# A change to a kernel

A Trainium2 kernel in raw Bass. Each change is traced through the code before it is run; then its result is given, and at the end why.

## The inputs

From the reference program:

~~~python
D_MODEL = 2048
BATCH = 1
SEQ = 512
DEPTH = 1
SB_HEADS = 8
SB_HEAD_DIM = 128
SB_WIDTH = SB_HEADS * SB_HEAD_DIM
SB_BLOCK = 128
HG_HEADS = 8
HG_KEY_DIM = 128
HG_VAL_DIM = 128
HG_K_WIDTH = HG_HEADS * HG_KEY_DIM
HG_V_WIDTH = HG_HEADS * HG_VAL_DIM
HG_CHUNK = 64
IN_COLS = 3 * SB_WIDTH + 2 * HG_K_WIDTH + 2 * HG_V_WIDTH + 2 * D_MODEL
D_FF = 5632
CONV_WIDTH = 3
EPS = 1e-6
kernel_name = "hybrid_stickbreaking_hgrn2_convffn"
_drawn_inputs = setup_inputs
def setup_inputs(seed: int = 0) -> dict:
    key = jax.random.key(seed)
    ks = jax.random.split(key, 16)
    f32 = jnp.float32
    nrm = lambda k, shape, s: jax.random.normal(k, shape, f32) * s
    return {
        "x": nrm(ks[0], (BATCH, SEQ, D_MODEL), 1.0),
        "g_mix": 1.0 + nrm(ks[1], (DEPTH, D_MODEL), 0.02),
        "w_in": nrm(ks[2], (DEPTH, D_MODEL, IN_COLS), D_MODEL ** -0.5),
        "g_q": 1.0 + nrm(ks[3], (DEPTH, SB_HEAD_DIM), 0.02),
        "g_k": 1.0 + nrm(ks[4], (DEPTH, SB_HEAD_DIM), 0.02),
        "lb_logits": nrm(ks[5], (DEPTH + 1, HG_K_WIDTH), 0.5),
        "g_hg_out": 1.0 + nrm(ks[6], (DEPTH, HG_VAL_DIM), 0.02),
        "p_a": nrm(ks[7], (DEPTH, SB_WIDTH, D_MODEL), SB_WIDTH ** -0.5),
        "p_b": nrm(ks[8], (DEPTH, HG_V_WIDTH, D_MODEL), HG_V_WIDTH ** -0.5),
        "w_o": nrm(ks[9], (DEPTH, D_MODEL, D_MODEL), D_MODEL ** -0.5),
        "g_ffn": 1.0 + nrm(ks[10], (DEPTH, D_MODEL), 0.02),
        "w_up": nrm(ks[11], (DEPTH, D_MODEL, 2 * D_FF), D_MODEL ** -0.5),
        "conv_w": nrm(ks[12], (DEPTH, CONV_WIDTH, 2 * D_FF), CONV_WIDTH ** -0.5),
        "conv_b": nrm(ks[13], (DEPTH, 2 * D_FF), 0.02),
        "w_down": nrm(ks[14], (DEPTH, D_FF, D_MODEL), D_FF ** -0.5),
    }
def setup_inputs(seed=0):
    import zlib
    import numpy as np
    out = dict(_drawn_inputs(seed))
    spreads = {}
    factors = {'g_mix': 4.102,
     'g_q': 28.393,
     'g_k': 26.674,
     'lb_logits': 2.908,
     'g_hg_out': 8.0,
     'g_ffn': 13.263,
     'conv_b': 13.085}
    for name, (base, spread) in spreads.items():
        noise = np.random.default_rng([zlib.crc32(name.encode()), seed]).standard_normal(out[name].shape)
        drawn = base * np.exp(spread * noise) if base else spread * noise
        out[name] = __import__('jax').numpy.asarray(drawn.astype(out[name].dtype))
    for name, factor in factors.items():
        out[name] = (out[name] * factor).astype(out[name].dtype)
    return out
~~~

## The kernel

This version passes the check below. Parts that the changes do not touch are left out, as marked.

~~~python
import numpy as np
import concourse.bass as bass
from concourse import mybir
F32 = mybir.dt.float32
F32R = mybir.dt.float32r
I32 = mybir.dt.int32
ALU = mybir.AluOpType
ACT = mybir.ActivationFunctionType
P = 128
SEQ = 512
DM = 2048
KT = DM // P
# ... lines 13 to 42 left out
KP = KT // 2
# ... lines 44 to 46 left out
WC = 7 * P
GROUPS_F = [[0, 1]] + [list(range(4 * g + 2, 4 * g + 6)) for g in range(10)] + [[FT - 2, FT - 1]]
STAGES, END_STAGES, END = 2, 8, 168
LAST = 2
# ... lines 51 to 57 left out
        slots += [("up", f, kp) for kp in range(KP)]
        if 2 <= f < 6:
            slots += [("down", [whole(c, 0), whole(c + 1, 0)]) for c in range(4 * (f - 2), 4 * (f - 1), 2)]
        elif f >= 6:
            slots += [("down", [whole(c, (f - 2) // 4)]) for c in range((f - 2) % 4 * 4, (f - 2) % 4 * 4 + 4)]
    def pair(c):
        nonlocal d
        d += 2
        return [("down", [(c, d - 2, GROUPS_F[10], True, False)]),
                ("down", [(c, d - 2, GROUPS_F[11], False, True), (c + 1, d - 1, GROUPS_F[11], True, False)]),
                ("down", [(c + 1, d - 1, GROUPS_F[10], False, True)])]
    slots += pair(8)
    slots += [("down", [whole(c, 11), whole(c + 1, 11)]) for c in range(0, 8, 2)]
    return slots + pair(10) + pair(12) + pair(14)
TABLE = feed_forward_slots()
SLOTS = len(TABLE)
# ... lines 74 to 79 stand in the diff
assert SLOTS == 528 and TABLE[LOOP0] == ("up", 6, 0) and TABLE[LOOP_END] == ("up", 38, 0)
DOWNS = sorted((d, c) for t in TABLE if t[0] == "down" for c, d, _, _, last in t[1] if last)
assert END == min(part[1] for t in TABLE[START_F[-1] + CYCLE:] for part in t[1])
assert [d for d, c in DOWNS] == list(range((len(GROUPS_F) - 1) * KT + 8))
S4, A12, A22, A11, S1, S3, S2 = range(7)
B21, B22, B11, T1, T3, T2, T4 = range(7)
PRODUCTS = [(A11, B11, 0, 0), (S2, T2, 0, 1), (A12, B21, 1, 0), (S4, B22, 1, 1),
            (A22, T4, 2, 0), (S1, T1, 2, 1), (S3, T3, 3, 0)]
DVE_STEPS4 = 7
TILES_G = HEADS * HEAD_TILES
TILES2 = TILES_G + GATES
TILES3 = TILES2 + 2 * KT
ROW = [0, 512, 896, 1152, 1280]
P_MIX, P_FFN, P_CONV = 0, KT, 2 * KT
P_LB0 = P_CONV + 2 * FT * 4
P_LB1 = P_LB0 + HEADS
P_GQ = P_LB1 + HEADS
P_GK, P_GH = P_GQ + 1, P_GQ + 2
# ... lines 98 to 105 stand in the diff
    def did(self, ins):
        ins.then_inc(self.sem, 1)
        self.n += 1
    def wait(self, back=0):
        self.eng.wait_ge(self.sem, self.base + (self.n - back))
def build_program(nc, x_t, wstream, wgates, wslots, wfirst, params, out_t):
    gates_dram = nc.dram_tensor("gates_scratch", (KT, 2, P, SEQ), F32, kind="Internal").ap()
    sums_dram = nc.dram_tensor("sums_scratch", (NGATE + NPRE, P, WC), F32, kind="Internal").ap()
    base = (nc.sbuf_base + 63) // 64 * 64
    T = SEQ * 4
    def sb(name, cols, at, dt=F32):
        return nc.alloc_sbuf_tensor_at(name, [P, cols], dt, offset=base + at)
    w_raw = [sb(f"w_raw{j}", UC, 8 * UC * j) for j in range(WSLOTS)]
    w_lo = [sb(f"w_lo{j}", UC, 8 * UC * j, F32R) for j in range(WSLOTS)]
    w_hi = [sb(f"w_hi{j}", UC, 8 * UC * j + 4 * UC, F32R) for j in range(WSLOTS)]
    R1 = 12 * WSLOTS * UC
# ... lines 122 to 219 left out
    sem = nc.alloc_semaphore
# ... lines 221 to 227 left out
    u_hi_ready, u_ready, x_sq_ready = sem("u_hi_ready"), sem("u_ready"), sem("x_sq_ready")
    sumsq_ready, rms_sum, rms_ms, rms_rs, rms_step = (
        sem(n) for n in ("sumsq_ready", "rms_sum", "rms_ms", "rms_rs", "rms_step"))
    lb_exp, lb_max = sem("lb_exp"), sem("lb_max")
    sq_hi_ready, sq_ready, ssq_done, ms_ready, rs_ready = (
        sem("sq_hi_ready"), sem("sq_ready"), sem("ssq_done"), sem("ms_ready"), sem("rs_ready"))
    qk_ready, vt_done, vt_ready = sem("qk_ready"), sem("vt_done"), sem("vt_ready")
    z_done, z_masked, log1p_ready, sp_ready = sem("z_done"), sem("z_masked"), sem("log1p_ready"), sem("sp_ready")
    sp_hi_ready, sp_lo_ready, c_done, prob_ready = (
        sem("sp_hi_ready"), sem("sp_lo_ready"), sem("c_done"), sem("prob_ready"))
    mix_done, sig_ready, silu_done = sem("mix_done"), sem("sig_ready"), sem("silu_done")
    xl_ready, lev_done, sel_ready, cross_ready = (
        sem("xl_ready"), sem("lev_done"), sem("sel_ready"), sem("cross_ready"))
    yb_ready = sem("yb_ready")
    prod_ready, prod_hi_ready, prod_lo_ready = sem("prod_ready"), sem("prod_hi_ready"), sem("prod_lo_ready")
# ... lines 243 to 249 stand in the diff
    gate_sig, m_raw_ready, m_hi_ready, m_ready = (
        sem("gate_sig"), sem("m_raw_ready"), sem("m_hi_ready"), sem("m_ready"))
    xr_in = [sem(f"xr_in{j}") for j in range(2)]
    h_stored = [sem(f"h_stored{j}") for j in range(2)]
    h_sq_ready, v_raw_ready, t_step, t_ready, v_hi_ready, v_ready = (
        sem("h_sq_ready"), sem("v_raw_ready"), sem("t_step"), sem("t_ready"), sem("v_hi_ready"), sem("v_ready"))
    w4_in = [sem(f"w4_in{j}") for j in range(RING)]
    w4_step, w4_sums, w4_hi_ready, w4_ready, slot_done = (
        sem("w4_step"), sem("w4_sums"), sem("w4_hi_ready"), sem("w4_ready"), sem("slot_done"))
    p1_ready, up_out, first_out, a_ready, dve4_step = (
        sem("p1_ready"), sem("up_out"), sem("first_out"), sem("a_ready"), sem("dve4_step"))
    pad_ready, conv_start, conv_ready, silu_ready = (
        sem("pad_ready"), sem("conv_start"), sem("conv_ready"), sem("silu_ready"))
    s_raw_ready, s_hi_ready, s_ready = sem("s_raw_ready"), sem("s_hi_ready"), sem("s_ready")
    down_out = sem("down_out")
# ... lines 265 to 277 left out
        at_ = LOOP0 + c
# ... lines 279 to 283 left out
    def summed(n):
        return isinstance(n, int) and n < NPRE
# ... lines 286 to 318 left out
    with nc.Block() as block:
        @block.sync
        def _(sp_):
            def load_unit(n, slot):
                sp_.dma_start(w_raw[slot][:, :], wstream[n, :, :]
                              if isinstance(n, int) else wstream[bass.ds(n, 1), :, :]
                              .rearrange("o p c -> (o p) c")).then_inc(w_in_slot[slot], 16)
            def load_slot(n, ring):
                sp_.dma_start(w4_raw[ring][:, 0:SC], wslots[n, :, :]
                              if isinstance(n, int) else wslots[bass.ds(n, 1), :, :]
                              .rearrange("o p c -> (o p) c")).then_inc(w4_in[ring], 16)
            XC = KT * SEQ // 8
            sp_.dma_start(par[:, :], params).then_inc(par_in, 16)
            load_unit(0, 0)
            for e in range(8):
                sp_.dma_start(x_in[:, e * XC:(e + 1) * XC], x_t[:, e * XC:(e + 1) * XC]).then_inc(x_arrived[e], 16)
                if e == 2:
                    load_unit(1, 1)
            load_unit(2, 2)
            load_unit(3, 3)
            with sp_.Fori(1, START_P // WSLOTS) as r:
# ... lines 340 to 346 stand in the diff
                if j % 2 == 0:
                    sp_.dma_start(w_raw[n % WSLOTS][:, 0:WC], sums_dram[j // 2, :, :]).then_inc(w_in_slot[n % WSLOTS], 16)
                else:
                    sp_.dma_start(w_raw[n % WSLOTS][:, 0:SC], wgates[j // 2, :, :]).then_inc(w_in_slot[n % WSLOTS], 16)
            with sp_.Fori(START2 // WSLOTS, START4 // WSLOTS) as r:
# ... lines 352 to 358 stand in the diff
                else:
                    sp_.wait_ge(slot_done, n - RING + 1)
                sp_.dma_start(w4_raw[n % RING][:, :], sums_dram[NGATE + n, :, :]).then_inc(w4_in[n % RING], 16)
            with sp_.Fori(NPRE // RING, SLOTS // RING) as r:
                for ring in range(RING):
                    sp_.wait_ge(slot_done, r * RING + (ring + 1 - RING))
                    load_slot(r * RING + ring, ring)
            _, c = DOWNS[-LAST]
            d = max(d for d, c_ in DOWNS[:-LAST] if c_ >= c)
            for e in range(d + 1 - STAGES, d + 1):
                _, done, value = stage_of(e)
                sp_.wait_ge(done, value)
            sp_.wait_ge(slot_done, SLOTS - RING)
            sp_.dma_start(part_sum[:, :], out_t[:, c * SEQ:]).then_inc(part_sum_in, 16)
            sp_.wait_ge(last_ready, 1)
            sp_.dma_start(out_t[:, c * SEQ:(c + 1) * SEQ], last_out[:, 0:SEQ]).then_inc(last_stored, 16)
            for half in range(2):
                at_ = SEQ + HALF * half
                sp_.wait_ge(last_ready, 2 + half)
                sp_.dma_start(out_t[:, c * SEQ + at_:c * SEQ + at_ + HALF],
                              last_out[:, at_:at_ + HALF]).then_inc(last_stored, 16)
            sp_.wait_ge(last_stored, 16 * 3)
        @block.gpsimd
        def _(pool):
# ... lines 383 to 390 left out
            step(pool.memset(nmask[:, :], MASKED))
            step(pool.affine_select(out=ident[:, :], in_=ones[:, :], compare_op=ALU.is_equal, fill=0.0,
                                    base=0, pattern=[[-1, P]], channel_multiplier=1))
            step(pool.affine_select(out=ntri[:, :], in_=nones[:, :], compare_op=ALU.is_ge, fill=0.0,
                                    base=0, pattern=[[-1, P]], channel_multiplier=1))
            step(pool.affine_select(out=nmask[:, :], in_=nmask[:, :], compare_op=ALU.is_ge, fill=0.0,
                                    base=0, pattern=[[-1, P]], channel_multiplier=1))
            for L in range(LEVELS):
                m, g = 1 << L, 64 >> L
                mv = lmask[:, L * 64:(L + 1) * 64].rearrange("p (j r) -> p j r", j=g)
                ov = ones[:, 0:64].rearrange("p (j r) -> p j r", j=g)
                step(pool.affine_select(out=mv, in_=ov, compare_op=ALU.is_ge, fill=0.0,
                                        base=0, pattern=[[-2 * m, g], [0, m]], channel_multiplier=1))
                step(pool.affine_select(out=mv, in_=mv, compare_op=ALU.is_ge, fill=0.0,
                                        base=m - 1, pattern=[[2 * m, g], [0, m]], channel_multiplier=-1))
# ... lines 406 to 423 stand in the diff
                    pool.wait_ge(unit_done, WSLOTS + turn * HEAD_UNITS + 10)
                for stage_ in range(3, -1, -1):
                    if 0 <= turn - stage_ < batches:
                        first_sums(stage_, turn - stage_)
            def load_gates(c, j):
                src = gates_dram[c, :, :, :] if isinstance(c, int) else \
                    gates_dram[bass.ds(c, 1), :, :, :].rearrange("o a p c -> (o a) p c")
                pool.dma_start(g_in[j][:, :].rearrange("p (a c) -> p a c", a=2),
                               src.rearrange("a p c -> p a c")).then_inc(gate_in[j], 16)
            for g in range(GATES):
                if g == GATES - 2:
                    for j in range(2):
                        pool.wait_ge(gate_stored[j], 16 * 2)
                    pool.wait_ge(unit_done, gate_unit(GATE_PAIRS - 1) - 1)
                    for j in range(2):
# ... lines 439 to 463 left out
            for d, c in DOWNS[:-LAST]:
                buf, done, _ = stage_of(d)
                pool.wait_ge(down_out, GROUP + d + 1)
                pool.dma_start(out_t[:, c * SEQ:(c + 1) * SEQ], buf[:, :], accum_op=ALU.add).then_inc(done, 16)
                while seen < (d if d < END else d - END_STAGES + 2):
                    _, done, value = stage_of(seen)
                    pool.wait_ge(done, value)
                    pool.sem_inc(stage_free, 1)
                    seen += 1
            for d in range(seen, len(DOWNS) - LAST):
                _, done, value = stage_of(d)
                pool.wait_ge(done, value)
        @block.scalar
        def _(act):
# ... lines 478 to 517 left out
            def inv_sqrt_start(ready, value, done):
# ... lines 519 to 521 left out
                act.activation(rs[:, :], rs[:, :], ACT.Exp, scale=-0.5).then_inc(done, 1)
# ... lines 523 to 526 left out
            def head_steps(i, hh, p):
                def per(a, b):
                    return i * (HEADS_PER_BODY * a) + (hh * a + b)
# ... lines 530 to 571 left out
                        ins = act.activation(S[:, b * SEQ + b * P:(b + 1) * SEQ], Z[b][:, b * P:SEQ], ACT.Exp)
                    ins.then_inc(prob_ready, 1)
                    tile_ready(3)
                    act.activation(pre[:, :], pre[:, :], ACT.Sigmoid).then_inc(sig_ready, 1)
                    tile_ready(4)
                    act.activation(rs[:, :], qn[:, :], ACT.Sigmoid).then_inc(sig_ready, 1)
                if p == 10 + 3 * late:
                    act.wait_ge(mix_done, per(2, 1))
                    act.activation(cols(y_raw, per(1, 0)), misc_a[:, :], ACT.Copy).then_inc(act_step, 1)
                    steps.n += 1
                if p == 12 + late:
                    act.wait_ge(vt_done, per(2, 2))
                    act.activation(v_tok[:, :], misc_b[:, :], ACT.Copy).then_inc(vt_ready, 1)
                    act.wait_ge(prod_ready, per(2, 2))
                    act.activation(prod_hi[:, :], prod[:, :], ACT.Copy).then_inc(prod_hi_ready, 1)
                if p == 13 + late:
# ... lines 588 to 605 stand in the diff
                    for p in range(HEAD_UNITS):
                        split_ahead(0, i, BODY1, hh * HEAD_UNITS + p)
                        if not (isinstance(i, int) and hh == 0):
                            head_steps(i, hh - 1, HEAD_UNITS + p)
                        head_steps(i, hh, p)
            phase1_body(0)
            first = steps.n
            with act.Fori(1, HEADS // HEADS_PER_BODY) as i:
                steps.base, steps.n = (i - 1) * ACT_STEPS1, first
                phase1_body(i)
                assert steps.n == first + ACT_STEPS1, steps.n - first
            steps.base, steps.n = 0, first + (HEADS // HEADS_PER_BODY - 1) * ACT_STEPS1
            def gate_hi(j):
                n = START_P + j
                if j % 2 == 0:
                    act.wait_ge(w_in_slot[n % WSLOTS], 16 * (n // WSLOTS + 1))
# ... lines 622 to 630 left out
            def high_sums(kp):
                act.wait_ge(gt_ready, kp + 1)
                act.activation(t_hi[kp][:, :], t_raw[:, :], ACT.Copy).then_inc(t_hi_ready, 1)
# ... lines 634 to 640 left out
                act.activation(y_hi[:, c * YC:(c + 1) * YC], y_raw[:, c * YC:(c + 1) * YC],
                               ACT.Copy).then_inc(y_hi_ready, 1)
            for u in range(2 * GATE_TILES):
                if u + LEAD < 2 * GATE_TILES:
                    split_ahead(START_G, 0, 0, u)
                else:
                    gate_hi(u + LEAD - 2 * GATE_TILES)
                if u == 0:
                    load_tables(EXP_LN_SET)
                head_steps(HEADS // HEADS_PER_BODY, -1, HEAD_UNITS + u)
                if u in T_UNITS:
                    high_sums(T_UNITS.index(u))
            for j in range(PAIR_SLOTS):
                if j > 0 and j % KP == 0:
                    gate_p1(j // KP - 1)
                if j + LEAD < PAIR_SLOTS:
# ... lines 657 to 662 stand in the diff
            load_tables(SIGMOID_SET)
            with act.Fori(0, KT // 2) as i:
                for c in range(2):
                    for p in range(2):
                        split_ahead(START2, i, 2 * 2, 2 * c + p)
                        if p == 0:
                            act.wait_ge(gate_in[c], i * 16 + 16)
                            act.activation(g_in[c][:, :], g_in[c][:, :], ACT.Sigmoid).then_inc(gate_sig, 1)
                        if p == 1:
                            act.wait_ge(m_raw_ready, i * 2 + (c + 1))
                            act.activation(cols(m_hi, i * 2 + c), cols(m_raw, i * 2 + c),
                                           ACT.Copy).then_inc(m_hi_ready, 1)
            def tile3(c):
                i = c // 2
                act.wait_ge(tile_out, 2 + TILES3 + c + 1)
                if c % 2 == 0 and i >= 3:
# ... lines 679 to 745 left out
            def position(n):
# ... lines 747 to 798 left out
                if f == FT - 1:
# ... lines 800 to 808 left out
                    if q > CYCLE:
                        for c, d, _, _, last in TABLE[n - 1][1]:
# ... lines 811 to 820 left out
        def _(dve):
# ... lines 822 to 859 left out
            steps.did(dve.tensor_tensor(x_sq[:, 0:XC], x_sq[:, 0:XC], x_sq[:, XC:2 * XC], ALU.add))
            split_lo(3, 3)
            dve.wait_ge(x_sq_ready, 4)
            steps.did(dve.tensor_tensor(x_sq[:, 2 * XC:3 * XC], x_sq[:, 2 * XC:3 * XC],
                                        x_sq[:, 3 * XC:4 * XC], ALU.add))
            split_lo(4, 0)
            steps.wait()
            steps.did(dve.tensor_tensor(x_sq[:, 0:XC], x_sq[:, 0:XC], x_sq[:, 2 * XC:3 * XC], ALU.add))
            steps.wait()
            steps.did(dve.tensor_tensor(x_sq[:, 0:XC // 2], x_sq[:, 0:XC // 2], x_sq[:, XC // 2:XC], ALU.add))
            steps.wait()
            dve.tensor_tensor(sq[:, :], x_sq[:, 0:SEQ], x_sq[:, SEQ:2 * SEQ], ALU.add).then_inc(sumsq_ready, 1)
            dve.wait_ge(lb_exp, 1)
            steps.did(dve.tensor_tensor(lb[:, 2 * HEADS:3 * HEADS], lb[:, 0:HEADS], lb[:, HEADS:2 * HEADS], ALU.add))
# ... lines 874 to 878 left out
            steps.did(dve.tensor_scalar(lb[:, HEADS:2 * HEADS], lb[:, 0:HEADS], -1.0, 1.0, ALU.mult, ALU.add))
            STEPS0 = steps.n
            def mean_square(psum, width, done):
                dve.tensor_scalar(ms[:, :], psum[:, :], 1.0 / width, EPS, ALU.mult, ALU.add).then_inc(done, 1)
            def newton(st, out):
# ... lines 884 to 887 left out
                st.did(dve.tensor_scalar(tmp[:, :], tmp[:, :], -0.5, 1.5, ALU.mult, ALU.add))
# ... lines 889 to 918 left out
            def select(rnd):
                for L in ROUND[rnd]:
                    m, g = 1 << L, 64 >> L
                    zb, at_ = LEVEL_AT[L]
                    mask = lmask[:, L * 64:(L + 1) * 64].rearrange("p (j r) -> p j r", j=g) \
                        .bitcast(I32).unsqueeze(1).broadcast_to((P, NB, g, m))
                    data = Z[zb][:, at_:at_ + 256].rearrange("p (b j r) -> p b j r", b=NB, j=g)
                    ins = dve.copy_predicated(diagonal(m), mask, data)
                    if rnd == 0 or L != ROUND[rnd][-1]:
                        steps.did(ins)
                        steps.wait()
                        dve.memset(wait_cell[:, :], 0.0)
                if rnd == 0:
                    mask = ident[:, :].bitcast(I32).unsqueeze(1).broadcast_to((P, NB, P))
                    ins = dve.copy_predicated(diagonal(0), mask,
                                              Z[2][:, :].rearrange("p (b t) -> p b t", b=NB))
                ins.then_inc(sel_ready, 1)
            def head_steps(i, hh, p):
                def per(a, b):
                    return i * (HEADS_PER_BODY * a) + (hh * a + b)
# ... lines 939 to 971 left out
                if p in SUMSQ[late]:
                    k = SUMSQ[late][p]
# ... lines 974 to 984 left out
                if p == 6 + 3 * late:
                    dve.wait_ge(z_done, per(1, 1))
                    for b in range(NB):
                        ins = dve.tensor_tensor(Z[b][:, b * P:(b + 1) * P], Z[b][:, b * P:(b + 1) * P],
                                                mask[:, :], ALU.add)
                    ins.then_inc(z_masked, 1)
                if p == 7 + 3 * late:
# ... lines 992 to 994 left out
                    for b in range(NB):
                        ins = dve.scalar_tensor_tensor(out=sp[:, ROW[b]:ROW[b + 1]], in0=Z[b][:, b * P:SEQ],
                                                       scalar=0.0, in1=za[:, ROW[b]:ROW[b + 1]],
                                                       op0=ALU.max, op1=ALU.add)
# ... lines 999 to 1006 left out
                if p == 10 + 2 * late:
                    dve.wait_ge(sig_ready, per(3, 1))
                    steps.did(dve.tensor_scalar(pre[:, :], pre[:, :], col(lb, per(1, HEADS)),
                                                col(lb, per(1, 0)), ALU.mult, ALU.add))
# ... lines 1011 to 1013 left out
                    steps.did(dve.tensor_scalar(kn[:, :], pre[:, :], -1.0, 1.0, ALU.mult, ALU.add))
                    steps.wait()
                    dve.wait_ge(silu_done, per(2, 1))
                if p == 11 + late:
                    take(5, v_in[:, :])
                    dve.tensor_tensor(prod[:, 0:SEQ], qn[:, :], kn[:, :], ALU.mult).then_inc(prod_ready, 1)
                    level(0)
                    level(1)
                if p == 12 + late:
                    dve.wait_ge(prod_hi_ready, per(1, 1))
                    dve.tensor_tensor(prod_lo[:, :], prod[:, :], prod_hi[:, :].bitcast(F32),
                                      ALU.subtract).then_inc(prod_lo_ready, 1)
                    level(2)
                    level(3)
                    dve.sem_inc(xl_ready, 1)
                if p == 13 + late:
                    take(6, og[:, :])
# ... lines 1031 to 1041 stand in the diff
                    steps.did(dve.tensor_tensor(cq[:, 0:P], qn[:, P:2 * P], pre[:, P:2 * P], ALU.mult))
                    steps.did(dve.tensor_tensor(kc[:, 0:3 * P], kn[:, 0:3 * P], suf[:, 0:3 * P], ALU.mult))
                    steps.wait(2)
                    steps.did(dve.tensor_scalar(cq[:, 4 * P:5 * P], cq[:, 5 * P:6 * P],
                                                pre[:, 3 * P - 1:3 * P], None, ALU.mult))
                    steps.did(dve.tensor_scalar(cq[:, P:2 * P], cq[:, 3 * P:4 * P],
                                                pre[:, 2 * P - 1:2 * P], None, ALU.mult))
# ... lines 1049 to 1061 stand in the diff
                    dve.wait_ge(silu_done, per(2, 2))
                    dve.tensor_tensor(yb, yb, og[:, :], ALU.mult).then_inc(yb_ready, 1)
            def phase1_body(i):
                for hh in range(HEADS_PER_BODY):
                    for p in range(HEAD_UNITS):
                        split_ahead(0, i, BODY1, hh * HEAD_UNITS + p)
                        if not (isinstance(i, int) and hh == 0):
                            head_steps(i, hh - 1, HEAD_UNITS + p)
                        head_steps(i, hh, p)
            phase1_body(0)
            first = steps.n
            with dve.Fori(1, HEADS // HEADS_PER_BODY) as i:
                steps.base, steps.n = (i - 1) * DVE_STEPS1, first
                phase1_body(i)
                assert steps.n == first + DVE_STEPS1, steps.n - first
            steps.base, steps.n = 0, first + (HEADS // HEADS_PER_BODY - 1) * DVE_STEPS1
# ... lines 1078 to 1083 left out
            def u_whole(kp):
                if kp == 0:
                    dve.wait_ge(mix_done, 2 * HEADS)
                if kp == 2:
                    dve.wait_ge(ssq_done, 3 * HEADS)
                at_ = 2 * kp * SEQ
                dve.tensor_tensor(u_raw[kp][:, :], u_hi[:, at_:at_ + 2 * SEQ].bitcast(F32),
                                  u_lo[:, at_:at_ + 2 * SEQ].bitcast(F32), ALU.add).then_inc(u_raw_ready, 1)
            def u_sums(kp):
                u = u_raw[kp]
                dve.wait_ge(u_raw_ready, kp + 1)
                dve.wait_ge(t_kp_ready, kp)
                dve.tensor_tensor(part(t_raw, 0), part(u, 1), part(u, 0), ALU.subtract).then_inc(gt_step, 1)
                dve.tensor_tensor(part(t_raw, 1), part(u, 3), part(u, 1), ALU.subtract)
                dve.wait_ge(gt_step, 2 * kp + 1)
                dve.tensor_tensor(part(t_raw, 2), part(u, 3), part(t_raw, 0), ALU.subtract).then_inc(gt_step, 1)
                dve.wait_ge(gt_step, 2 * kp + 2)
                dve.tensor_tensor(part(t_raw, 3), part(u, 2), part(t_raw, 2), ALU.subtract).then_inc(gt_ready, 1)
            def low_sums(kp):
                dve.wait_ge(t_hi_ready, kp + 1)
                dve.tensor_tensor(t_lo[kp][:, :], t_raw[:, :], t_hi[kp][:, :].bitcast(F32),
                                  ALU.subtract).then_inc(t_kp_ready, 1)
            def gate_sums(j):
# ... lines 1107 to 1109 left out
                dve.tensor_tensor(blocks(w, S1, 2).rearrange("p (a c) -> p a c", a=2),
                                  blocks(w, 0).unsqueeze(1).broadcast_to((P, 2, P)),
                                  blocks(w, A22, 2).rearrange("p (a c) -> p a c", a=2),
                                  ALU.add).then_inc(gw_step, 1)
                dve.wait_ge(gw_step, u * 2 + 1)
                dve.tensor_tensor(blocks(w, S2), blocks(w, S1), blocks(w, A11), ALU.add).then_inc(gw_step, 1)
                dve.wait_ge(gw_step, u * 2 + 2)
                dve.tensor_tensor(blocks(w, S4), blocks(w, A12), blocks(w, S2), ALU.add).then_inc(gw_sums, 1)
# ... lines 1118 to 1122 left out
            def gate_pair(k, q):
                b0, done = gate_bank(k), 5 * k
                stores = 16 * ((GATE_TILES + 2 * k) // 2)
                if q == 0:
# ... lines 1127 to 1129 left out
                    dve.wait_ge(gate_step, done + 1)
# ... lines 1131 to 1134 left out
                if q == 1:
                    dve.wait_ge(gate_stored[1], stores)
                    dve.wait_ge(gate_step, done + 2)
                    dve.tensor_tensor(g_out[1][:, :].rearrange("p (a c) -> p a c", a=2),
                                      gv_sum[:, :].unsqueeze(1).broadcast_to((P, 2, HALF)),
                                      bank[b0 + 2][:, :].rearrange("p (a c) -> p a c", a=2), ALU.add).then_inc(gate_step, 1)
                if q == 2:
                    dve.wait_ge(gate_stored[0], stores)
                    dve.wait_ge(gate_step, done + 3)
                    dve.tensor_tensor(g_out[0][:, :], bank[b0 + 1][:, :], gg_sum[:, :], ALU.add).then_inc(gate_step, 1)
                if q > 2:
                    dve.wait_ge(gate_step, done + (5, 4)[q - 3])
# ... lines 1147 to 1151 left out
                dve.tensor_tensor(y_lo[:, c * YC:(c + 1) * YC], y_raw[:, c * YC:(c + 1) * YC],
                                  y_hi[:, c * YC:(c + 1) * YC].bitcast(F32), ALU.subtract).then_inc(y_ready, 1)
            for u in range(2 * GATE_TILES):
                if u + LEAD < 2 * GATE_TILES:
                    split_ahead(START_G, 0, 0, u)
                if u == 2 * GATE_TILES - 2:
                    gate_lo(0)
                if u == 2 * GATE_TILES - 1:
                    gate_sums(1)
                head_steps(HEADS // HEADS_PER_BODY, -1, HEAD_UNITS + u)
                if u % 2 == 1:
                    gate_tile(u // 2)
                if u in T_UNITS:
                    kp = T_UNITS.index(u)
                    u_whole(kp)
                    if kp > 0:
# ... lines 1168 to 1174 stand in the diff
                if j + 1 < PAIR_SLOTS:
                    gate_lo(j + 1)
                else:
# ... lines 1178 to 1183 stand in the diff
                    y_low(1)
            split_lo(START2 + 1, (START2 + 1) % WSLOTS)
            y_low(2)
            y_low(3)
            for q in range(5):
                gate_pair(GATE_PAIRS - 1, q)
            step2 = steps.n
            with dve.Fori(0, KT // 2) as i:
                for c in range(2):
                    for p in range(2):
                        split_ahead(START2, i, 2 * 2, 2 * c + p)
                        g = g_in[c][:, p * SEQ:(p + 1) * SEQ]
                        if p == 0:
                            dve.wait_ge(gate_sig, i * 2 + (c + 1))
                        dve.wait_ge(unit_done, i * 4 + (WSLOTS + START2 + 2 * c + p + 1))
                        dve.tensor_tensor((tmp, og)[p][:, :], bank[BANKS2[2 * c + p]][:, :], g,
                                          ALU.mult).then_inc(tile_out, 1)
                        if p == 1:
                            mr = cols(m_raw, i * 2 + c)
                            dve.wait_ge(tile_out, i * 4 + (2 + TILES2 + 2 * c + 2))
                            dve.tensor_tensor(mr, tmp[:, :], og[:, :], ALU.add).then_inc(m_raw_ready, 1)
# ... lines 1205 to 1211 left out
            def tile3(c):
                j, i = c % 2, c // 2
                done = START3 + 2 * c + 2 if i < KP - 1 else START4 - 1 + j
# ... lines 1215 to 1217 left out
                dve.wait_ge(unit_done, WSLOTS + done)
                dve.tensor_tensor(hb[j][:, :], bank[BANKS3[j]][:, :], xr[j][:, :], ALU.add).then_inc(tile_out, 1)
                dve.wait_ge(h_sq_ready, c + 1)
                steps.wait()
                steps.did(dve.tensor_tensor(og[:, :], og[:, :], sq[:, :], ALU.add))
# ... lines 1223 to 1239 left out
            def sums(n):
# ... lines 1241 to 1246 left out
                dve.tensor_tensor(blocks(w, S1, 2).rearrange("p (a c) -> p a c", a=2),
                                  blocks(w, 0).unsqueeze(1).broadcast_to((P, 2, P)),
                                  blocks(w, A22, 2).rearrange("p (a c) -> p a c", a=2),
                                  ALU.add).then_inc(w4_step, 1)
                dve.wait_ge(w4_step, u * 2 + 1)
                dve.tensor_tensor(blocks(w, S2), blocks(w, S1), blocks(w, A11), ALU.add).then_inc(w4_step, 1)
                dve.wait_ge(w4_step, u * 2 + 2)
                dve.tensor_tensor(blocks(w, S4), blocks(w, A12), blocks(w, S2), ALU.add).then_inc(w4_sums, 1)
# ... lines 1255 to 1292 left out
            def take_up(n, f):
# ... lines 1294 to 1296 left out
                dve.tensor_tensor(a_pad[1][:, PAD:PAD + SEQ].rearrange("p (a c) -> p a c", a=2),
                                  v_sum[:, :].unsqueeze(1).broadcast_to((P, 2, HALF)),
                                  bank[b0 + 2][:, :].rearrange("p (a c) -> p a c", a=2), ALU.add).then_inc(dve4_step, 1)
                dve.wait_ge(dve4_step, fn * DVE_STEPS4 + 3)
                dve.tensor_tensor(a_pad[0][:, PAD:PAD + SEQ], bank[b0 + 1][:, :], g_sum[:, :],
                                  ALU.add).then_inc(first_out if f == 1 else up_out, 1)
# ... lines 1303 to 1313 left out
            def conv_tap(n, f, which, tap):
# ... lines 1315 to 1321 left out
                ins = dve.scalar_tensor_tensor(out=y[:, :], in0=a_pad[which][:, PAD - 2 + tap:PAD - 2 + tap + SEQ],
                                               scalar=col(par, at_ + tap), in1=y[:, :], op0=ALU.mult, op1=ALU.add)
# ... lines 1324 to 1426 left out
            dve.tensor_tensor(last_out[:, 0:SEQ], bank[GROUP + DOWNS[-2][0] % GROUP][:, :], part_sum[:, 0:SEQ],
                              ALU.add).then_inc(last_ready, 1)
            for half in range(2):
# ... lines 1430 to 1434 left out
                dve.tensor_tensor(last_out[:, SEQ + at_:SEQ + at_ + HALF],
                                  bank[half][:, 0:HALF],
                                  part_sum[:, SEQ + at_:SEQ + at_ + HALF], ALU.add).then_inc(last_ready, 1)
        @block.tensor
        def _(pe):
# ... lines 1440 to 1465 left out
            def mix(out):
# ... lines 1467 to 1470 left out
                ins.then_inc(mix_done, 1)
# ... lines 1472 to 1487 left out
            def head_steps(i, hh, p):
                def per(a, b):
                    return i * (HEADS_PER_BODY * a) + (hh * a + b)
# ... lines 1491 to 1495 left out
                if p in SUMSQ[late]:
                    pe.wait_ge(sq_ready, nth(SUMSQ[late][p]))
# ... lines 1498 to 1508 left out
                    to_tokens()
                if p == 9 + 3 * late:
                    pe.wait_ge(sp_lo_ready, per(1, 1))
                    for b in range(NB):
                        for b2 in range(b, NB):
                            for part in (sp_hi, sp_lo):
                                ins = nc.tensor.matmul(Z[b][:, b2 * P:SEQ],
                                                       (ntri_r if b2 == b else nones_r)[:, :],
                                                       part[:, ROW[b2]:ROW[b2 + 1]],
                                                       start=False, stop=True, skip_group_check=True)
                    ins.then_inc(c_done, 1)
                if p == 10 + 3 * late:
                    pe.wait_ge(prob_ready, per(1, 1))
                    pe.wait_ge(vt_ready, per(2, 1))
                    mix(misc_a)
# ... lines 1524 to 1530 stand in the diff
                        nc.tensor.matmul(Z[2][:, :], ones_r[:, :], part[:, 0:SEQ],
                                         start=part is prod_hi, stop=part is prod_lo)
                    for part in (prod_hi, prod_lo):
# ... lines 1534 to 1540 stand in the diff
                    nc.tensor.matmul(Z[3][:, 0:2 * P], kc[:, P:2 * P], cq[:, 3 * P:5 * P], start=True, stop=True)
# ... lines 1542 to 1548 stand in the diff
                    mix(misc_b)
            def phase1_body(i):
                for hh in range(HEADS_PER_BODY):
                    late = isinstance(i, int) and hh == 0
                    for p in range(HEAD_UNITS):
                        t, half = divmod(p, 2)
                        if half == 0 and not (late and t in (2, 3)):
                            pe.wait_ge(tile_out, i * (HEADS_PER_BODY * HEAD_TILES) + (hh * HEAD_TILES + t + 1))
                        unit(i * BODY1 + (hh * HEAD_UNITS + p), (hh * HEAD_UNITS + p) % WSLOTS,
                             t if late and t < 4 else (hh * HEAD_TILES + t) % 2,
                             u_hi, u_lo, UK * half, half == 0, half == 1,
                             u_ready if late and p < 2 else None, 1, sum_x if late and p == 4 else None)
                        if not late:
                            head_steps(i, hh - 1, HEAD_UNITS + p)
                        head_steps(i, hh, p)
            phase1_body(0)
# ... lines 1565 to 1616 left out
            def up_slot(n):
                _, f, kp = entry(n)
# ... lines 1619 to 1726 left out
def kernel(x, g_mix, w_in, g_q, g_k, lb_logits, g_hg_out, p_a, p_b, w_o, g_ffn, w_up, conv_w, conv_b, w_down):
# ... lines 1728 to 1738 left out
    arrays = {
# ... lines 1740 to 1743 left out
        "wfirst": whole_slots(np.concatenate([gates[::2], wslots[:NPRE]])),
# ... lines 1745 to 1752 left out
~~~

## The check

Each version is built for the chip and then run in the instruction-level simulator with its race detector on. The run must end, and the outputs must be finite and agree with the reference within bounds. A version can fail by a data race, a semaphore race, a deadlock, NaN or inf, wrong values, a read of memory that it has not written, or a refusal by the build. The simulator fills memory that was never written with NaN and refuses most reads of bytes that still belong to an earlier tile. The race detector takes semaphore waits and drains, with what follows from them, as order. Queue order serves between TensorE's matmuls and transposes, except in the row-tile case below; on another engine it does not order a compute instruction's write after an earlier compute instruction's read, whatever the distance. It also counts as data races, when nothing orders them, two engines on one PSUM bank and 32-partition quadrant, reads included; two matmuls from different row tiles of one tiling mode into one bank and quadrant; and two Pool instructions in which different Q7 cores both read or both write the same 16 partitions, the cores being counted from each operand's start partition. A wait on an engine's compute instruction covers its earlier compute instructions. Most reads of SBUF or PSUM bytes last written under another tensor's name are refused, padding included.

## Change 1, to the kernel above

~~~diff
--- before.py
+++ after.py
@@ -74,6 +74,7 @@
 LOOP0, BODY, LOOPS = 56, 96, 4
 LOOP_END = LOOP0 + LOOPS * BODY
 NPRE, NGATE, BATCH = 24, PAIR_SLOTS // 2, 12
+LANES = 3
 UPS = [sum(t[0] == "up" for t in TABLE[NPRE:n]) for n in range(SLOTS + 1)]
 START_F = [TABLE.index(("up", f, 0)) for f in range(FT)]
 assert [t[1] for t in TABLE[:NPRE]] == [f for f in range(3) for _ in range(KP)] and NPRE % RING == 0
@@ -98,8 +99,8 @@
 NPAR = P_GQ + 3
 EXP_LN_SET, SIGMOID_SET = 6, 2
 DVE_STEPS1, ACT_STEPS1 = 108, 18
-SUMSQ = [{2: "q", 4: "k", 20: "out"}, {6: "q", 7: "k", 21: "out"}]
-T_UNITS = [4, 5, 8, 9, 10, 11, 12, 13]
+SUMSQ = [{2: "q", 4: "k", 21: "out"}, {6: "q", 7: "k", 21: "out"}]
+T_UNITS = [5, 6, 8, 10, 11, 12, 14]
 class Steps:
     def __init__(self, eng, sem):
         self.eng, self.sem, self.base, self.n = eng, sem, 0, 0
@@ -243,7 +244,7 @@
     u_raw_ready, gt_step, gt_ready, t_hi_ready, t_kp_ready = (
         sem("u_raw_ready"), sem("gt_step"), sem("gt_ready"), sem("t_hi_ready"), sem("t_kp_ready"))
     gw_step, gw_sums, gp1_ready, gate_step = sem("gw_step"), sem("gw_sums"), sem("gp1_ready"), sem("gate_step")
-    sums_step = [sem(f"sums_step{j}") for j in range(4)]
+    sums_step = [[sem(f"sums_step{j}_{lane}") for lane in range(LANES)] for j in range(4)]
     gate_stored = [sem(f"gate_stored{j}") for j in range(2)]
     y_hi_ready, y_ready = sem("y_hi_ready"), sem("y_ready")
     gate_in = [sem(f"gate_in{j}") for j in range(2)]
@@ -340,7 +341,8 @@
                 for slot in range(WSLOTS):
                     sp_.wait_ge(unit_done, r * WSLOTS + (slot + 1))
                     load_unit(r * WSLOTS + slot, slot)
-            sp_.wait_ge(sums_step[3], 16 * NGATE)
+            for lane in range(LANES):
+                sp_.wait_ge(sums_step[3][lane], 16 * (NGATE // LANES))
             for j in range(PAIR_SLOTS):
                 n = START_P + j
                 sp_.wait_ge(unit_done, n + 1)
@@ -352,7 +354,8 @@
                 for slot in range(WSLOTS):
                     sp_.wait_ge(unit_done, r * WSLOTS + (slot + 1))
                     load_unit(r * WSLOTS + (slot - PAIR_SLOTS), slot)
-            sp_.wait_ge(sums_step[3], 16 * (NGATE + NPRE))
+            for lane in range(LANES):
+                sp_.wait_ge(sums_step[3][lane], 16 * ((NGATE + NPRE) // LANES))
             for n in range(NPRE):
                 if n < RING:
                     sp_.wait_ge(unit_done, WSLOTS + START4 - WSLOTS + min(n, WSLOTS - 1) + 1)
@@ -406,18 +409,22 @@
             pool.sem_inc(const_ready, 1)
             def first_sums(stage_, batch):
                 if stage_ > 0:
-                    pool.wait_ge(sums_step[stage_ - 1], 16 * BATCH * (batch + 1))
+                    for lane in range(LANES):
+                        pool.wait_ge(sums_step[stage_ - 1][lane], 16 * (BATCH // LANES) * (batch + 1))
                 for n in range(batch * BATCH, (batch + 1) * BATCH):
+                    done = sums_step[stage_][n % LANES]
+                    if n >= LANES:
+                        pool.wait_ge(done, 16 * (n // LANES))
                     def at_(j, k=1):
                         return sums_dram[n, :, j * P:(j + k) * P]
                     if stage_ == 0:
-                        pool.dma_start(sums_dram[n, :, :], wfirst[n, :, :]).then_inc(sums_step[0], 16)
+                        pool.dma_start(sums_dram[n, :, :], wfirst[n, :, :]).then_inc(done, 16)
                     if stage_ == 1:
-                        pool.dma_start(at_(S1, 2), at_(A22, 2), accum_op=ALU.add).then_inc(sums_step[1], 16)
+                        pool.dma_start(at_(S1, 2), at_(A22, 2), accum_op=ALU.add).then_inc(done, 16)
                     if stage_ == 2:
-                        pool.dma_start(at_(S2), at_(S1), accum_op=ALU.add).then_inc(sums_step[2], 16)
+                        pool.dma_start(at_(S2), at_(S1), accum_op=ALU.add).then_inc(done, 16)
                     if stage_ == 3:
-                        pool.dma_start(at_(S4), at_(S2), accum_op=ALU.add).then_inc(sums_step[3], 16)
+                        pool.dma_start(at_(S4), at_(S2), accum_op=ALU.add).then_inc(done, 16)
             batches = (NGATE + NPRE) // BATCH
             for turn in range(batches + 3):
                 if turn < HEADS:
@@ -588,18 +595,18 @@
                     tile_ready(6)
                     act.wait_ge(silu_done, per(2, 1))
                     act.activation(rs[:, :], og[:, :], ACT.Sigmoid).then_inc(sig_ready, 1)
-                if p == 15 + late:
+                if p == 16 + late:
                     act.wait_ge(lev_done, per(2, 2))
                     act.activation(S[:, P:SEQ], Z[2][:, 0:3 * P], ACT.Copy)
                     act.activation(S[:, SEQ + 2 * P:2 * SEQ], Z[3][:, 0:2 * P], ACT.Copy)
                     act.activation(S[:, 2 * SEQ + 3 * P:3 * SEQ], Z[3][:, 2 * P:3 * P],
                                    ACT.Copy).then_inc(cross_ready, 1)
-                if p == 17 + late:
+                if p == 18 + late:
                     act.wait_ge(mix_done, per(2, 2))
                     act.activation(cols(y_raw, per(1, HEADS)), misc_b[:, :], ACT.Copy)
-                if p == 19 + late:
+                if p == 20:
                     squares_of(misc_b[:, :])
-                if p == 20 + late:
+                if p == 21:
                     inv_sqrt_start(ms_ready, nth("out"), rs_ready)
             def phase1_body(i):
                 for hh in range(HEADS_PER_BODY):
@@ -657,6 +664,8 @@
                     gate_hi(j + LEAD)
                 else:
                     split_ahead(START_P, 0, 0, j)
+                if j == 2:
+                    high_sums(KP - 1)
                 if j > PAIR_SLOTS - KP and j % 2 == 1:
                     y_high((j - (PAIR_SLOTS - KP)) // 2)
             gate_p1(GATE_PAIRS - 1)
@@ -1031,11 +1040,8 @@
                     level(4)
                     level(5)
                 if p == 14 + late:
-                    dve.wait_ge(lev_done, per(2, 1))
-                    dve.wait_ge(mix_done, per(2, 1))
                     dve.wait_ge(sig_ready, per(3, 3))
                     dve.tensor_tensor(og[:, :], og[:, :], rs[:, :], ALU.mult).then_inc(silu_done, 1)
-                    select(0)
                     level(6)
                     steps.did(dve.tensor_tensor(cq[:, 3 * P:4 * P], qn[:, 2 * P:3 * P], pre[:, 2 * P:3 * P], ALU.mult))
                     steps.did(dve.tensor_tensor(cq[:, 5 * P:6 * P], qn[:, 3 * P:4 * P], pre[:, 3 * P:4 * P], ALU.mult))
@@ -1049,13 +1055,18 @@
                     steps.wait()
                     dve.tensor_scalar(cq[:, 2 * P:3 * P], cq[:, 4 * P:5 * P],
                                       pre[:, 2 * P - 1:2 * P], None, ALU.mult).then_inc(xl_ready, 1)
-                if p == 16 + late:
+                if p == 14 + 2 * late:
+                    dve.wait_ge(mix_done, per(2, 1))
+                    dve.wait_ge(lev_done, per(2, 1))
+                    dve.memset(wait_cell[:, :], 0.0)
+                    select(0)
+                if p == 17 + late:
                     dve.wait_ge(lev_done, per(2, 2))
                     dve.memset(wait_cell[:, :], 0.0)
                     select(1)
-                if p == 19 + late:
+                if p == 20:
                     squares_lo("out")
-                if p == 21 + late:
+                if p == 23:
                     yb = cols(y_raw, per(1, HEADS))
                     steps.did(normed("out", yb, col(par, P_GH)))
                     steps.wait()
@@ -1168,7 +1179,7 @@
                         low_sums(kp - 1)
                     u_sums(kp)
                 if u == T_UNITS[-1] + 1:
-                    low_sums(KP - 1)
+                    low_sums(KP - 2)
             for j in range(PAIR_SLOTS):
                 if j + 2 < PAIR_SLOTS and j % 2 == 1:
                     gate_sums(j + 2)
@@ -1178,6 +1189,12 @@
                     split_lo(START2, START2 % WSLOTS)
                 if j >= KP and j % KP < 5:
                     gate_pair(j // KP - 1, j % KP)
+                if j == 0:
+                    u_whole(KP - 1)
+                if j == 2:
+                    u_sums(KP - 1)
+                if j == 4:
+                    low_sums(KP - 1)
                 if j == PAIR_SLOTS - 5:
                     y_low(0)
                 if j == PAIR_SLOTS - 2:
@@ -1524,7 +1541,7 @@
                 if p == 12 + late:
                     pe.wait_ge(tile_out, per(HEAD_TILES, 2 + 5 + 1))
                     to_tokens()
-                if p == 13 + late:
+                if p == 13 + 2 * late:
                     pe.wait_ge(xl_ready, per(2, 1))
                     pe.wait_ge(prod_lo_ready, per(1, 1))
                     for part in (prod_hi, prod_lo):
@@ -1534,7 +1551,7 @@
                         nc.tensor.matmul(Z[0][:, 0:NP - SEQ], ones_r[:, :], part[:, SEQ:NP],
                                          start=part is prod_hi, stop=part is prod_lo)
                     levels(0).then_inc(lev_done, 1)
-                if p == 15 + late:
+                if p == 16 + late:
                     pe.wait_ge(xl_ready, per(2, 2))
                     pe.wait_ge(sel_ready, per(2, 1))
                     nc.tensor.matmul(Z[2][:, 0:3 * P], kc[:, 0:P], cq[:, 0:3 * P], start=True, stop=True)
@@ -1542,7 +1559,7 @@
                     nc.tensor.matmul(Z[3][:, 2 * P:3 * P], kc[:, 2 * P:3 * P], cq[:, 5 * P:6 * P],
                                      start=True, stop=True)
                     levels(1).then_inc(lev_done, 1)
-                if p == 17 + late:
+                if p == 18 + late:
                     pe.wait_ge(sel_ready, per(2, 2))
                     pe.wait_ge(cross_ready, per(1, 1))
                     pe.wait_ge(vt_ready, per(2, 2))
~~~

### Trace

1. The hunks in order.
- `LANES = 3` is added.
- `SUMSQ[0]` "out" moves from 20 to 21; `T_UNITS` shrinks to seven entries.
- `sums_step` becomes 4 × 3 semaphores; the two SP waits and the waits and increments of `first_sums` go per lane.
- ACT head steps move: the `S` cross copies to `16 + late`, the `y_raw` copy to `18 + late`, `squares_of` to 20, `inv_sqrt_start` to 21.
- ACT gains `high_sums(KP - 1)` at `j == 2`.
- DVE: `select(0)` with its `mix_done` and `lev_done` waits moves to `14 + 2 * late`; `select(1)` to `17 + late`; `squares_lo` to 20; the `yb` block to 23.
- DVE: `low_sums(KP - 2)` at `u == 15`; `u_whole(7)`, `u_sums(7)`, `low_sums(7)` at `j` = 0, 2, 4.
- PE: `levels(0)` to `13 + 2 * late`, `levels(1)` to `16 + late`, `mix(misc_b)` to `18 + late`.

2. Constants. KT = 16, KP = 8. The tiles taken per head run to `take(6, ...)`, so HEAD_TILES = 7 and HEAD_UNITS = 14. A step p ≥ 14 runs in the next head at unit p − 14, and for the last head in the gate loop at u = p − 14. The highest step, 23, needs u = 9. The old `T_UNITS[-1] + 1` = 14 needed at least 15 trips, and `2 * GATE_TILES` is even, so at least 16. The new u = 15 is therefore inside the loop.

3. Do the lane counts add up? BATCH = 12 gives four DMAs per lane per batch. `batches = (NGATE + NPRE) // BATCH` with NPRE = 24 needs NGATE to be a multiple of 12 for the old final wait to be met, so NGATE // 3 is exact. With NGATE = 12: n = 0..2 wait on nothing; n = 3 waits lane 0 for 16, n = 11 waits lane 2 for 48, n = 35 waits lane 2 for 176. Each value counts exactly the earlier DMAs of that stage and lane. The stage wait for batch 0 is 64 per lane, for batch 2 it is 192, and SP waits 64 and then 192.

4. Is each wait met by one set of increments only? The Trainium skill, DMA: Bandwidth & Descriptors, warns that two DMAs in flight on one semaphore can fill each other's count. `pool.wait_ge(done, 16 * (n // LANES))` leaves one DMA in flight per semaphore, and DMA n + 3 issues only after n is complete, so 64 is reached only by the fourth DMA of that lane. In `first_sums` Pool waits only on DMAs it has itself issued, so these waits add no cycle. Eight more semaphores are allocated against the 256 on the core, of which some are reserved; the total cannot be formed from the printed lines.

5. The step counters. `select(0)` runs `steps.did` once per level wherever it stands; the new memset is not counted. DVE_STEPS1 = 108 is unchanged, and for late = 0 `select(0)` still falls in unit 14. It now follows the `steps.wait(2)` block, whose relative count covers only the cq and kc lines. On ACT neither the moved `S` cross copies nor the moved `y_raw` copy touches `steps.n`.

6. Do the positions form a cycle? Late = 0: PE 13 raises `lev_done` to 2h+1; DVE 14 raises `xl_ready` to 2h+2, then `select(0)` raises `sel_ready`; PE 16 waits both; ACT 16 and DVE 17 wait `lev_done` 2h+2; PE 18 waits `sel_ready` and `cross_ready`; ACT 18 waits `mix_done`; ACT 20 squares, DVE 20 lows, PE 21 sums, ACT 21, DVE 23. Late = 1: PE 15, DVE 15 (xl) and 16 (select), PE 17, ACT 17, DVE 18, PE 19, ACT 19, then the same tail. Every wait points at an equal or lower position, with the producer earlier in the chain.

7. What went with the removed waits? The block at `14 + late` writes `og`, `cq`, `kc` and runs `level(6)` without the `lev_done` and `mix_done` waits. The earlier PE readers of `cq` and `kc` belong to the previous head's `levels(1)` block, which DVE waited for in `select(1)`. `mix_done` guards `S`, which `diagonal` appears to address, and it moved with `select(0)`. Could `level(6)` overwrite operands that `levels(0)` still reads? `level(4)` and `level(5)` at `13 + late` already run with no `lev_done` wait, but the body of `level` and its buffers are left out, so the question stays open on printed lines.

8. Shared `sq`, `ms`, `rs` and the `nth` order. Late = 0: "out" of head h−1 at 21 is unit 7 of head h, after q at 2 and k at 4; before the change it was unit 6, also after k. The order q, k, out is kept. For head 0 the values are those already in `SUMSQ[1]`. ACT's `squares_of` at 20 and `inv_sqrt_start` at 21 match the old late positions.

9. Does `rs` get overwritten before the `yb` block reads it? `normed("out", ...)` now runs at DVE 23, unit 9 of the next head. The next printed write is `act.activation(rs[:, :], qn[:, :], ACT.Sigmoid)` behind `tile_ready(4)`. Tile 4 finishes on PE at unit 9 and DVE takes it at unit 9 or later. `phase1_body` calls `head_steps(i, hh - 1, HEAD_UNITS + p)` before `head_steps(i, hh, p)`, so the `yb` block, with its `steps.wait()`, precedes the take whose `tile_out` increment ACT waits on. That orders the write after the read. `og` is rewritten by `take(6, og)` at 13, four units later, with `steps.wait()` calls on later DVE instructions in between.

10. `misc_b` and the Z banks. `mix(misc_b)` lands at 18 (unit 4 of the next head); ACT reads it at units 4 and 6; the next printed writer is `to_tokens` at 12. `select(1)` reads Z at unit 3 or 4, and the next head's score matmuls precede `z_done` at DVE 6. PE's wait on `sel_ready` 2h+2 and `cross_ready` at unit 4 or 5 precedes them unless the score matmuls sit below unit 4; that line is left out, but k is only summed at unit 4.

11. The T chain. DVE: `u_whole(0)` at u = 5 waits `mix_done` 16, raised by PE at u = 4. `u_whole(2)` at u = 8 waits `ssq_done` 24, raised at PE u = 7. kp = 6 runs at u = 14; `low_sums(6)` at u = 15 raises `t_kp_ready` to 7. At j = 2 `u_sums(7)` waits `u_raw_ready` 8 and `t_kp_ready` 7, both earlier on DVE, which also orders its write to `t_raw` after the reads of kp = 6. ACT `high_sums(7)` waits `gt_ready` 8; `low_sums(7)` waits `t_hi_ready` 8. All counts still reach 8.

12. Does the late kp = 7 block the pair loop? PE first needs `t_hi[7]` at pair slot 7, given `j % KP`. DVE reaches j = 4 needing only `gate_sums(5)` and `gate_lo(5)`, the latter depending on ACT's `gate_hi`, issued LEAD slots ahead; ACT passes j = 2 once DVE does, and DVE at j = 2 needs `gate_hi(3)`, issued at ACT's j ≤ 2 before `high_sums` for LEAD ≥ 1. Whether `u_raw[7]` or `t_hi[7]` alias buffers busy in the gate loop is fixed in left-out allocations; writing them later than before shortens that overlap.

13. Weighing. No printed line shows a fault that is certain. The possible ones, in order met: `level(6)` without the `lev_done` wait (step 7), then the moved `misc_b` and Z accesses. The riskiest new access that can be traced is the `yb` read of `rs` at unit 9, closed by `tile_ready(4)` following the previous-head call in `phase1_body`. The forecast is a pass, with a data race as the main alternative.

Verdict before the run: it passes the check (chance of passing: 70 in 100).

### Result

The version passed the check. It also gave the right result on a Trainium2 chip.

## Why change 1 passed

A near version failed with a semaphore race:

~~~text
SemaphoreRace: Pool (I-700) waits for semaphore $165 sums_step0 >= 16, which can be met by Pool (I-696) (incremented it to 16) and also by Pool (I-698) (incremented it to 48): on hardware the wait may pass after either.
~~~

From that version to this one (the hunks that bear on the fault; 2 others are left out):

~~~diff
--- before.py
+++ after.py
@@ -75,5 +75,5 @@
 LOOP_END = LOOP0 + LOOPS * BODY
 NPRE, NGATE, BATCH = 24, PAIR_SLOTS // 2, 12
-AT_ONCE = 3
+LANES = 3
 UPS = [sum(t[0] == "up" for t in TABLE[NPRE:n]) for n in range(SLOTS + 1)]
 START_F = [TABLE.index(("up", f, 0)) for f in range(FT)]
@@ -245,5 +245,5 @@
         sem("u_raw_ready"), sem("gt_step"), sem("gt_ready"), sem("t_hi_ready"), sem("t_kp_ready"))
     gw_step, gw_sums, gp1_ready, gate_step = sem("gw_step"), sem("gw_sums"), sem("gp1_ready"), sem("gate_step")
-    sums_step = [sem(f"sums_step{j}") for j in range(4)]
+    sums_step = [[sem(f"sums_step{j}_{lane}") for lane in range(LANES)] for j in range(4)]
     gate_stored = [sem(f"gate_stored{j}") for j in range(2)]
     y_hi_ready, y_ready = sem("y_hi_ready"), sem("y_ready")
@@ -408,18 +410,20 @@
             def first_sums(stage_, batch):
                 if stage_ > 0:
-                    pool.wait_ge(sums_step[stage_ - 1], 16 * BATCH * (batch + 1))
+                    for lane in range(LANES):
+                        pool.wait_ge(sums_step[stage_ - 1][lane], 16 * (BATCH // LANES) * (batch + 1))
                 for n in range(batch * BATCH, (batch + 1) * BATCH):
-                    if n >= AT_ONCE:
-                        pool.wait_ge(sums_step[stage_], 16 * (n + 1 - AT_ONCE))
+                    done = sums_step[stage_][n % LANES]
+                    if n >= LANES:
+                        pool.wait_ge(done, 16 * (n // LANES))
                     def at_(j, k=1):
                         return sums_dram[n, :, j * P:(j + k) * P]
                     if stage_ == 0:
-                        pool.dma_start(sums_dram[n, :, :], wfirst[n, :, :]).then_inc(sums_step[0], 16)
+                        pool.dma_start(sums_dram[n, :, :], wfirst[n, :, :]).then_inc(done, 16)
                     if stage_ == 1:
-                        pool.dma_start(at_(S1, 2), at_(A22, 2), accum_op=ALU.add).then_inc(sums_step[1], 16)
+                        pool.dma_start(at_(S1, 2), at_(A22, 2), accum_op=ALU.add).then_inc(done, 16)
                     if stage_ == 2:
-                        pool.dma_start(at_(S2), at_(S1), accum_op=ALU.add).then_inc(sums_step[2], 16)
+                        pool.dma_start(at_(S2), at_(S1), accum_op=ALU.add).then_inc(done, 16)
                     if stage_ == 3:
-                        pool.dma_start(at_(S4), at_(S2), accum_op=ALU.add).then_inc(sums_step[3], 16)
+                        pool.dma_start(at_(S4), at_(S2), accum_op=ALU.add).then_inc(done, 16)
             batches = (NGATE + NPRE) // BATCH
             for turn in range(batches + 3):
~~~

The change could most easily have broken in the new throttle of `first_sums`. The near version kept one semaphore per stage and waited `16 * (n + 1 - AT_ONCE)`. DMAs n = 0, 1, 2 issue with no wait, so n = 3 waits `sums_step0 >= 16` with three in flight. The message names that wait (I-700) and two increments able to meet it, I-696 (to 16) and I-698 (to 48), likely DMAs 0 and 2.

The message shows the fault, and the Trainium skill, DMA: Bandwidth & Descriptors, states the rule: DMAs in flight on one semaphore can fill each other's count, so each in-flight slot needs its own semaphore.

Here `done = sums_step[stage_][n % LANES]` and `pool.wait_ge(done, 16 * (n // LANES))` hold DMA n back until DMA n − 3 of its lane is complete. Each semaphore carries one DMA at a time, and each multiple of 16 has one source. A batch puts four DMAs on each lane, so the stage waits rise by 64.

The earlier passing kernel also shared one semaphore per stage. Its Pool waits were only for whole batches, `16 * BATCH * (batch + 1)`, and `for stage_ in range(3, -1, -1)` placed that wait ahead of the next batch's DMAs on the same semaphore.

The trace in hindsight. Step 4 decided it: one DMA in flight per lane semaphore. Step 3's 16, 48, 176, 64 and 192 recount correctly, on an assumed NGATE = 12.

Step 11's "u = 7" holds for either value of `late`, since both entries of `SUMSQ` now put "out" at 21. Its "raised by PE at u = 4" takes `late` = 0 for the last head. The definition of `late` in `head_steps` is left out, but that head's steps below 14 already ran in the `Fori` body, and with `late` = 1 in the gate loop the steps at `13 + late` would run a second time.

Step 10 is false in "the next printed writer is `to_tokens` at 12": another `to_tokens()` call is printed just before `if p == 9 + 3 * late`, with its position left out.

Steps 7, 9, 10 and 12 rested on left-out bodies or allocations. The pass settles `level(6)`, `misc_b`, Z and `u_raw` aliasing for the race detector.

To carry over. When a change adds a wait that limits how many DMAs are in flight, list for each wait value the DMAs outstanding on that semaphore. The value must count every DMA issued on it so far, except one whose increment is ordered after the counted increments; one semaphore per in-flight slot gives that, a partial count of DMAs in flight together on a shared semaphore does not.
